# A change to a kernel

A Trainium2 kernel in raw Bass. Each change is traced through the code before it is run; then its result is given, and at the end why.

## The inputs

From the reference program:

~~~python
D_MODEL = 2048
BATCH = 1
SEQ = 256
DEPTH = 2
N_MIXERS = 4
HEAD_DIM = 128
GROUP_WIDTH = D_MODEL // N_MIXERS
MIX_WIDTH = N_MIXERS * GROUP_WIDTH
N_HEADS = GROUP_WIDTH // HEAD_DIM
Q_BLOCK = 128
ROPE_THETA = 10000.0
RMS_EPS = 1e-6
NEG_INF = -1e30
CMP_LEN = 32
CMP_STRIDE = 16
CMP_HIDDEN = HEAD_DIM
SEL_LEN = 64
SEL_TOPN = 16
WINDOW = 512
FORCED_BONUS = 1e6
MLA_Q_RANK = 384
MLA_KV_RANK = 128
MLA_NOPE = 128
MLA_ROPE = 64
MLA_V = 128
IN_WIDTH = sum(width for _, width in IN_SPLITS)
DEPTH_2 = 1
HEAD_DIM_2 = 64
A_HEADS = 8
A_WIDTH = A_HEADS * HEAD_DIM_2
DILATED_PAIRS = ((128, 1), (512, 4), (2048, 16))
B_WIDTH = 512
CONV_WIDTH = 31
C_Q_HEADS = 16
C_KV_HEADS = 2
C_WIDTH = C_Q_HEADS * HEAD_DIM_2
C_WINDOW = 128
MIX_WIDTH_2 = A_WIDTH + B_WIDTH + C_WIDTH
IN_WIDTHS = (A_WIDTH, A_WIDTH, A_WIDTH,
             B_WIDTH, B_WIDTH,
             C_WIDTH, C_KV_HEADS * HEAD_DIM_2, C_KV_HEADS * HEAD_DIM_2)
IN_WIDTH_2 = sum(IN_WIDTHS)
BLOCK = 128
EPS = 1e-6
def setup_inputs(seed=0):
    out = dict(first_inputs(seed))
    for name, value in second_inputs(seed + 1).items():
        if name != "x":
            out[name + "_2"] = value
    return out
def setup_inputs(seed=0):
    import zlib
    import numpy as np
    out = dict(_drawn_inputs(seed))
    spreads = {}
    factors = {'nsa_cmp_pos_k': 22.356,
     'nsa_cmp_pos_v': 6.719,
     'mla_q_norm_g': 8.0,
     'mla_kv_norm_g': 7.518,
     'norm1_g_2': 8.0,
     'a_q_g_2': 8.0,
     'a_k_g_2': 8.0,
     'conv_b_2': 25.149,
     'conv_ln_g_2': 45.393,
     'conv_ln_b_2': 43.131,
     'c_q_g_2': 8.0,
     'c_k_g_2': 8.0,
     'c_sinks_2': 149.316,
     'norm2_g_2': 6.082}
    for name, (base, spread) in spreads.items():
        noise = np.random.default_rng([zlib.crc32(name.encode()), seed]).standard_normal(out[name].shape)
        drawn = base * np.exp(spread * noise) if base else spread * noise
        out[name] = jnp.asarray(drawn.astype(out[name].dtype))
    for name, factor in factors.items():
        out[name] = (out[name] * factor).astype(out[name].dtype)
    return out
~~~

## The kernel

This version passes the check below. Parts that the changes do not touch are left out, as marked.

~~~python
from contextlib import ExitStack
import numpy as np
import concourse.bass as bass
from concourse import mybir
P = 128
F32 = mybir.dt.float32
F32R = mybir.dt.float32r
BF16 = mybir.dt.bfloat16
ALU = mybir.AluOpType
ACT = mybir.ActivationFunctionType
AX = mybir.AxisListType.X
LAYERS = 2
DM = 2048
T = 256
TB = T // P
KT = DM // P
# ... lines 17 to 19 left out
HD = 128
# ... lines 21 to 28 left out
GN = 512
RAW_SLOTS = 4
# ... lines 31 to 36 stand in the diff
    ("nsa_cmp_sel", ((2560, 512),), "t"),
    ("nsa_q", ((2048, 512),), "t"),
# ... lines 39 to 47 left out
    ("fox_gate", ((5392, 512),), "t"),
    ("mla_gate", ((6480, 512),), "t"),
# ... lines 50 to 57 stand in the diff
    ("a_q", ((0, 512),), "t"),
    ("a_k", ((512, 512),), "t"),
# ... lines 60 to 64 left out
        self.weight, self.pieces, self.kts, self.layout = weight, pieces, kts, layout
        self.pair, self.operand, self.ktiles, self.first, self.last = pair, operand, ktiles, first, last
# ... lines 67 to 76 left out
def with_compress_units(slots):
    units = [Unit("cmp_w1", tuple((c, HD) for c in range(0, 4 * HD, HD)), (2 * j, 2 * j + 1), "cmp", None, "cmp",
                  CMP_STRIDE, j == 0, j == CMP_STRIDE // 2 - 1) for j in range(CMP_STRIDE // 2)]
    for first, slot in zip((0, SLOT_UNITS), CMP_SLOTS):
        slots[slot] = [u for pair in zip(slots[slot], units[first:first + SLOT_UNITS]) for u in pair]
    return slots
def output_slots():
    units = [output_unit("w_out", g, pair, 7) for g in range(DM // GN) for pair in range(8)]
    units[6].after_mid = NG * 2
    return slots_of(units)
def output_slots_2():
# ... lines 88 to 90 left out
    slots = [[unit(0, 4), unit(0, 5)], [], [unit(1, 4), unit(1, 5)], [unit(0, 6)], [unit(0, 7), unit(1, 6)], [],
             [unit(1, 7), unit(0, 2), unit(0, 3)], [unit(1, 2), unit(1, 3), unit(0, 0), unit(0, 1)],
             [unit(1, 0), unit(1, 1), rest[0], rest[1]]]
    slots[6][1].after_mid = 21
    slots[7][2].after_mid = 22
    slots[8][2].after_mid = 23
# ... lines 97 to 99 left out
LAYER_SLOTS = with_compress_units(slots_of(input_units("w_in", GROUPS))) + output_slots()
# ... lines 101 to 103 left out
SLOTS_2 = slots_of(input_units("w_in_2", GROUPS_2)) + output_slots_2()
# ... lines 105 to 111 left out
def pages(base):
    kb = 1024
    at, off = {}, base
# ... lines 115 to 130 left out
    off = -(-off // OPERAND_ALIGN) * OPERAND_ALIGN
# ... lines 132 to 174 left out
    off = common_end
# ... lines 176 to 202 left out
    off = common_end
# ... lines 204 to 210 left out
def build(nc, d, out):
    with ExitStack() as ctx:
# ... lines 213 to 216 left out
        def sem(name):
            return ctx.enter_context(nc.semaphore(name))
# ... lines 219 to 225 left out
        ident = sb("ident", [P, P])
# ... lines 227 to 238 left out
        sq_sums, rstd = cols(16), cols(16)
        norm_g = cols(16)
        x_sums, x_rstd = cols(TB), cols(TB)
# ... lines 242 to 251 left out
        hid_pos = cols(2)
# ... lines 253 to 256 left out
        gq_c, gk_c, gq_a, gk_a = cols(1), cols(1), cols(1), cols(1)
# ... lines 258 to 262 left out
        xn, y = sb("xn", [P, DM]), sb("y", [P, TB, DM])
# ... lines 264 to 268 left out
        w_uq, post_g = sb("w_uq", [P, 3, 768]), sb("post_g", [P, DM])
# ... lines 270 to 282 left out
        bias = sb("bias", [P, 512])
# ... lines 284 to 294 left out
        xn2 = sb("xn2", [P, DM])
        prob2, probT2 = sb("prob2", [P, 1536]), sb("probT2", [P, 1536])
        tmp2 = sb("tmp2", [P, TB, 512])
        cqn, aqn, akn = sb("cqn", [P, TB, 512]), sb("aqn", [P, TB, 512]), sb("akn", [P, TB, 512])
        cqT, ckT, ckn, cv = sb("cqT", [P, 4, T]), sb("ckT", [P, 2, T]), sb("ckn", [P, TB, 2, P]), sb("cv", [P, TB, 128])
# ... lines 300 to 310 left out
        xn3 = sb("xn3", [P, DM])
        silu, act_a = sb("silu", [P, TB, 512]), sb("act", [P, TB, 512])
        psum = ctx.enter_context(nc.psum_tensor("psum", [P, 8, 512], F32))
        acc = [psum[:, 0:2, :], psum[:, 2:4, :]]
        accf = [a.rearrange("p b c -> p (b c)") for a in acc]
        st = psum[:, 4:8, :].rearrange("p b c -> p (b c)")
        all_banks = psum[:, :, :].rearrange("p b c -> p (b c)")
        raw_loaded = [sem(f"raw_loaded{i}") for i in range(RAW_SLOTS)]
        hi_done = sem("hi_done")
        lo_done = sem("lo_done")
        unit_used = sem("unit_used")
        stage_done = sem("stage_done")
        act_mid_done = sem("act_mid_done")
        dve_mid_done = sem("dve_mid_done")
        named = {}
        def s(name):
            if name not in named:
                named[name] = sem(name)
# ... lines 329 to 335 stand in the diff
        w2_loaded = sem("w2_loaded")
        bias_loaded = sem("bias_loaded")
        post_g_loaded = sem("post_g_loaded")
        block2_loads = sem("block2_loads")
        out_stored = sem("out_stored")
        norm_g_loaded = sem("norm_g_loaded")
        ffn_high = sem("ffn_high")
# ... lines 343 to 352 left out
        BIAS_GROUPS = [g for g, (_, _, layout) in enumerate(GROUPS) if layout == "t"]
# ... lines 354 to 375 left out
        for slot in LAYER_SLOTS:
            for unit in slot:
                row = list(loads_before[-1])
# ... lines 379 to 390 left out
        wait_passed = {name: sem(f"{name}_wait_passed") for name in ("sp", "pe", "act", "dve", "pool")}
# ... lines 392 to 401 left out
        def split_high(place, n, unit):
            act = nc.scalar
            act.wait_ge(raw_loaded[n % RAW_SLOTS], pieces_loaded(place, n))
            act.wait_ge(unit_used, place.units + n + 1)
            k = len(unit.kts)
            act.activation(wh[:, n % SPLIT_SLOTS, 0:k, 0:unit.n], raw[:, n % RAW_SLOTS, 0:k, 0:unit.n],
                           ACT.Copy).then_inc(hi_done, 1)
        def split_low(place, n, unit):
            dve = nc.vector
            dve.wait_ge(hi_done, place.units + n + 1)
            k = len(unit.kts)
            dve.tensor_tensor(out=wl[:, n % SPLIT_SLOTS, 0:k, 0:unit.n], in0=raw[:, n % RAW_SLOTS, 0:k, 0:unit.n],
                              in1=wh[:, n % SPLIT_SLOTS, 0:k, 0:unit.n].bitcast(F32),
                              op=ALU.subtract).then_inc(lo_done, 1)
        def multiply(place, n, unit, operand=None):
# ... lines 417 to 461 left out
        def act_mid(place, h, units, mid):
            act = nc.scalar
            act.wait_ge(unit_used, SPLIT_SLOTS + place.units + units)
            act.wait_ge(stage_done, place.slots + h + 2)
            stand_alone(act, "act")
            mid()
            act.drain().then_inc(act_mid_done, 1)
        def dve_mid(place, h, units, mid):
            dve = nc.vector
            dve.wait_ge(unit_used, SPLIT_SLOTS + place.units + units)
            dve.wait_ge(stage_done, place.slots + h + 2)
            stand_alone(dve, "dve")
            mid()
            dve.drain().then_inc(dve_mid_done, 1)
# ... lines 476 to 537 left out
        def over(ap, m):
            return ap.unsqueeze(1).to_broadcast([ap.shape[0], m, ap.shape[1]])
# ... lines 540 to 550 left out
        def dve_rope(src, dst, tmp, cos, sin, m, half, parts=P):
# ... lines 552 to 577 left out
        def pool_rstd(count, name, parts, sums=sq_sums, rstd=rstd):
            pool = nc.gpsimd
            pool.wait_ge(s(name + "_sums"), count)
            stand_alone(pool, "pool")
            for part, width in parts:
                pool.tensor_scalar(out=sums[:, part], in0=sums[:, part], scalar1=1.0 / width, scalar2=EPS,
                                   op0=ALU.mult, op1=ALU.add).then_inc(s(name + "_ms"), 1)
            pool.wait_ge(s(name + "_ms"), count * len(parts))
            stand_alone(pool, "pool")
            lo_, hi_ = min(part.start for part, _ in parts), max(part.stop for part, _ in parts)
# ... lines 588 to 594 stand in the diff
                for ct in tiles:
# ... lines 596 to 605 left out
                eng.drain()
                if eng is not nc.vector and j:
# ... lines 608 to 640 stand in the diff
            return nc.vector.scalar_tensor_tensor(out=xl[:, kt, :], in0=src, scalar=norm_g[:, kt:kt + 1],
                                                  in1=xh[:, kt, :].bitcast(F32), op0=ALU.mult, op1=ALU.subtract)
        def act_operand(place, name, part):
            nc.scalar.wait_ge(s(name + "_turned"), PARTS * (place.once - 1) + part + 1)
            for kt in (2 * part, 2 * part + 1):
                ins = x_high(kt, all_banks[:, x_column(kt):x_column(kt) + T])
            ins.then_inc(s(name + "_high"), 1)
        def dve_operand(place, name, part):
            nc.vector.wait_ge(s(name + "_high"), PARTS * (place.once - 1) + part + 1)
# ... lines 650 to 675 stand in the diff
            for j in range(4):
# ... lines 677 to 680 left out
        def act_mix_high(place, name, hi, kt0, bank):
            nc.scalar.activation(hi[:, kt0:kt0 + 4, :].rearrange("p k t -> p (k t)"),
                                 st[:, bank * 512:bank * 512 + 1024], ACT.Copy).then_inc(s(name + "_mix_high"), 1)
        def dve_mix_low(place, name, hi, lo, kt0, bank):
            nc.vector.wait_ge(s(name + "_mix_high"), place.once)
# ... lines 686 to 707 left out
        def _(sp):
# ... lines 709 to 720 stand in the diff
            for slot in SLOTS_2:
# ... lines 722 to 736 left out
            sp.wait_ge(out_stored, 16 * 4)
        @block.gpsimd
        def _(pool):
            def load(dst, src, signal):
                pool.dma_start(dst, src, allow_slow_non_contiguous=True).then_inc(signal, 16)
# ... lines 742 to 748 stand in the diff
                def mat(name):
                    return d[name][bass.ds(l, 1), :, :].rearrange("a k n -> (a k) n")
# ... lines 751 to 773 stand in the diff
                pool.wait_ge(s("pre_operand"), PARTS * place.once)
                load(norm_g, d["norm_gains"][bass.ds(l + 1, 1), :, :].rearrange("a p t -> (a p) t"), norm_g_loaded)
                pool_rstd(place.once, "mla", [(slice(2 * tb + i, 2 * tb + i + 1), width) for tb in range(TB)
                                              for i, width in ((0, 384), (1, 128))])
                for i in range(1, len(BIAS_GROUPS)):
                    pool.wait_ge(dve_mid_done, place.slots + 2 * BIAS_GROUPS[i - 1] + 3)
# ... lines 780 to 784 left out
            def head_rstd(name, n):
                pool_rstd(1, name, [(slice(0, n), 64)])
            pool.wait_ge(act_mid_done, place.slots + 1)
            pool.wait_ge(dve_mid_done, place.slots + 1)
            pool.wait_ge(stage_done, place.slots + 1)
# ... lines 790 to 797 left out
            pool.wait_ge(s("first2_turned"), PARTS)
            load(conv_raw[0:TAPS, :], d["conv_w_2"][0, :, :], block2_loads)
# ... lines 800 to 807 stand in the diff
            head_rstd("aq2", 16)
# ... lines 809 to 813 left out
            with pool.Fori(0, 2) as i:
                for g in range(2):
                    pool.wait_ge(dve_mid_done, down_place(i).slots + g + 2)
                    pool.dma_start(out[:, bass.ds(i * (2 * GN) + g * GN, GN)].rearrange("(b p) n -> p b n", p=P),
                                   x[:, :, bass.ds(i * (2 * GN) + g * GN, GN)]).then_inc(out_stored, 16)
        @block.tensor
        def _(pe):
# ... lines 821 to 829 stand in the diff
                    for j in range(4):
# ... lines 831 to 836 left out
                    pe.wait_ge(layer_loads, 16 * LAYER_LOADS * place.once)
# ... lines 838 to 864 left out
                def nsa_compress_hidden():
                    n_rows = 2 * CMP_ROWS
                    for i in range(2):
                        for half in range(2):
                            part = cmp_sum[0:n_rows, (2 * half + i) * HD:(2 * half + i + 1) * HD]
# ... lines 870 to 872 left out
                    for i in range(2):
                        for half in range(2):
                            part = cmp_sum[0:n_rows, (2 * half + i) * HD:(2 * half + i + 1) * HD]
# ... lines 876 to 988 left out
                }
# ... lines 990 to 1001 stand in the diff
                    ins = pe.transpose(st[:, 1536 + j * TAPS:1536 + (j + 1) * TAPS],
                                       conv_raw[0:TAPS, j * P:(j + 1) * P], ident[0:TAPS, 0:TAPS])
                return ins
            def turn_c_keys():
# ... lines 1006 to 1010 left out
            def turn_pairs(src, bank):
                for j in range(4):
                    for tb in range(TB):
                        ins = pe.transpose(st[:, bank * 512 + j * T + tb * P:bank * 512 + j * T + (tb + 1) * P],
                                           src[:, tb, j * P:(j + 1) * P], ident[:, :])
                return ins
# ... lines 1017 to 1047 left out
            def c_scores(group, first):
                return small_scores(cqT, lambda j: ckT[:, group, :], first, c_mask)
# ... lines 1050 to 1059 left out
                                    stop=j == 3)
                return ins
# ... lines 1062 to 1076 stand in the diff
                14: turn_probs2, 15: lambda: both(lambda: turn_pairs(aqn, 0), lambda: c_values(1, 4)),
                16: lambda: both(lambda: turn_pairs(akn, 0), lambda: turn_pairs(o_c[1], 2)),
# ... lines 1079 to 1081 left out
                25: lambda: turn_final_x(range(0, 8)), 27: lambda: turn_final_x(range(8, EARLY_KT)),
            }
# ... lines 1084 to 1098 stand in the diff
                pl = ffn_place(i)
# ... lines 1100 to 1111 left out
            for i in range(2):
                pl = down_place(i)
                for g in range(2):
                    for j, unit in enumerate(down_units(g)):
                        if i == 0 and g == 0 and unit.kts[0] == FFN_KT - 4:
                            pe.wait_ge(act_mid_done, down_place(0).slots + 1)
                            pe.wait_ge(dve_mid_done, down_place(0).slots + 1)
# ... lines 1119 to 1123 left out
        def _(act):
# ... lines 1125 to 1133 stand in the diff
                        n += 1
# ... lines 1135 to 1144 stand in the diff
                        for i, (a, b) in enumerate(((0, 384), (384, 512))):
                            act.activation(st[:, tb * 512 + a:tb * 512 + b], c[:, tb, a:b], ACT.Square,
                                           accum_out=sq_sums[:, 2 * tb + i:2 * tb + i + 1])
                    act.drain().then_inc(s("mla_sums"), 1)
                def latents_turned():
                    act.wait_ge(layer_loads, 16 * LAYER_LOADS * place.once)
# ... lines 1151 to 1200 left out
                def output_squares(g):
                    for tb in range(TB):
                        act.activation(st[:, tb * GN:(tb + 1) * GN], acc[g % 2][:, tb, :], ACT.Square,
                                       accum_out=den[:, 2 * g + tb:2 * g + tb + 1])
# ... lines 1205 to 1207 left out
                slots_with_mids(place, LAYER_SLOTS, {
# ... lines 1209 to 1229 left out
                    29: lambda: output_squares(0), 31: lambda: output_squares(1), 33: lambda: output_squares(2),
# ... lines 1231 to 1240 stand in the diff
                squares(pair, n)
                act.drain().then_inc(s(name + "_squares"), 1)
            def turned_scaled(dst, gain):
                act.activation(dst, st[:, 0:dst.free_size()], ACT.Copy, scale=gain)
# ... lines 1245 to 1261 left out
            def conv_silu():
                for ct in range(4):
                    act.activation(conv_sq[:, ct, :], conv_y[:, ct, :], ACT.Silu, scale=ln_g[:, ct:ct + 1],
                                   bias=ln_b[:, ct:ct + 1])
            def conv_high():
                act.activation(mh2[:, 4:8, :], conv_sq[:, :, :], ACT.Copy).then_inc(s("conv_high2"), 1)
            def flat(t):
                return t.rearrange("p a b -> p (a b)")
            def final_x_high(kts):
                act.wait_ge(norm_g_loaded, 16 * (LAYERS + 2))
# ... lines 1272 to 1274 left out
            def last_x_high():
                for part in range(2):
                    act.wait_ge(s("second3_turned"), part + 1)
# ... lines 1278 to 1280 left out
            units = gate_up_units()
            def first_ffn_splits():
# ... lines 1283 to 1293 stand in the diff
                9: lambda: (head_squares("cq12", 0, 512), conv_input()),
                10: lambda: (act_mix_high(place, "c0", mh2, 8, 2), turned_scaled(flat(cqT[:, :, :]), gq_c)),
# ... lines 1296 to 1307 left out
            def act_turned(i):
# ... lines 1309 to 1315 stand in the diff
                pl = ffn_place(i)
                for n, unit in enumerate(units):
                    if not (first and n < SLOT_UNITS):
                        split_high(pl, n, unit)
# ... lines 1320 to 1326 stand in the diff
                        act_mid(pl, 0, FFN_SLOT_ENDS[0], nothing if first else lambda: act_turned(i))
                    elif n == 11:
# ... lines 1329 to 1346 left out
        def _(dve):
            def tt(out_, in0, in1, op):
                return dve.tensor_tensor(out=out_, in0=in0, in1=in1, op=op)
            def flat(t):
                return t.rearrange("p a b -> p (a b)")
            dve.sem_inc(lo_done, RAW_SLOTS)
            dve.sem_inc(dve_mid_done, 1)
            dve.memset(one, 1.0)
            dve.memset(minus_one, -1.0)
# ... lines 1356 to 1367 stand in the diff
                        n += 1
# ... lines 1369 to 1377 stand in the diff
                    total += BIAS_DMAS[i]
                    bias_after[g] = total
                def biased(g, parts):
                    dve.wait_ge(bias_loaded, 16 * ((place.once - 1) * BIAS_TOTAL + bias_after[g]))
                    dve_evacuate_biased(g % 2, parts)
                def features(pair, dst):
                    tt(dst[:, :, :], accf[pair].rearrange("p (h t) -> p h t", h=H), over(rstd_rows[:, :], H), ALU.mult)
                    return dve.drain()
# ... lines 1386 to 1392 stand in the diff
                    for tb in range(TB):
# ... lines 1394 to 1405 left out
                def compressed_blocks():
                    dve.tensor_copy(rope_in_m[:, :, 0:4, :].rearrange("p b h c -> p b (h c)"),
                                    st[:, 1024:1536].rearrange("p (b n) -> p b n", b=TB))
                    dve.wait_ge(s("cmp_high"), place.once)
# ... lines 1410 to 1476 left out
                def sb_softplus():
                    dve.wait_ge(s("sb_softplus"), place.once)
# ... lines 1479 to 1492 left out
                def gate(name, g):
# ... lines 1494 to 1496 left out
                    dve.wait_ge(s(name + "_gate_silu"), place.once)
                    tt(o[:, :, :], o[:, :, :], gate_silu[:, :, :], ALU.mult)
                def low(name, kt0):
                    dve_mix_low(place, name, mh, ml, kt0, 0)
# ... lines 1501 to 1518 stand in the diff
                    3: keys_and_compressed_tokens, 4: compressed_blocks, 5: nsa_queries,
# ... lines 1520 to 1536 left out
                    29: lambda: output_group(0), 31: lambda: output_group(1), 33: lambda: output_group(2),
# ... lines 1538 to 1544 stand in the diff
            done = [0]
            def head_sums(name, n):
                m = TB * n // 64
                dve.wait_ge(s(name + "_squares"), 1)
                dve.tensor_reduce(out=sq_sums[:, 0:m].rearrange("p (b h) -> p b h", b=TB),
                                  in_=tmp2[:, :, 0:n].rearrange("p b (h c) -> p b h c", c=64), axis=AX, op=ALU.add)
                dve.drain().then_inc(s(name + "_sums"), 1)
            def head_scale(name, pair, n, dst):
                m = TB * n // 64
                dve.wait_ge(s(name + "_rstd"), 1)
                for tb in range(TB):
                    part = rstd[:, tb * m // 2:(tb + 1) * m // 2]
                    dve.tensor_scalar(out=part, in0=part, scalar1=x_rstd[:, tb:tb + 1], scalar2=None, op0=ALU.mult)
                dve.drain()
                for tb in range(TB):
                    tt(dst(tb), acc[pair][:, tb, 0:n].rearrange("p (h c) -> p h c", c=64),
                       bc(rstd[:, tb * m // 2:(tb + 1) * m // 2], 64), ALU.mult)
            def row_scaled(dst, src):
# ... lines 1563 to 1577 stand in the diff
                return lambda tb: t[:, tb, :].rearrange("p (h c) -> p h c", c=64)
# ... lines 1579 to 1630 left out
            def add_output(*groups):
                for g in groups:
# ... lines 1633 to 1640 stand in the diff
                    x_low(kt, st[:, (kt - kts[0]) * T:(kt - kts[0] + 1) * T])
            units = gate_up_units()
            def first_ffn_splits():
# ... lines 1644 to 1651 stand in the diff
                8: lambda: dve_copy_half(probT2),
                9: lambda: (head_sums("cq12", 512), small_out(o_c[0], 4), dve_taps(9),
                            head_scale("cq12", 0, 512, split_heads(cqn))),
                10: lambda: (dve_mix_low(place, "c0", mh2, ml2, 8, 2), dve_taps(10)),
# ... lines 1656 to 1671 left out
            def last_x_low():
                for part in range(2):
                    dve.wait_ge(s("second3_high"), 3 + part)
# ... lines 1675 to 1677 left out
            def act_low(i):
                dve.wait_ge(ffn_high, i)
# ... lines 1680 to 1686 stand in the diff
            def ffn_step(i, first):
# ... lines 1688 to 1702 left out
            def down_out(i, g):
                part = slice((2 * i + g) * GN, (2 * i + g + 1) * GN)
# ... lines 1705 to 1766 left out
    gains = np.concatenate([given["pre_norm_g"], given["norm1_g_2"], given["norm2_g_2"]])
# ... lines 1768 to 1777 left out
~~~

## The check

Each version is built for the chip and then run in the instruction-level simulator with its race detector on. The run must end, and the outputs must be finite and agree with the reference within bounds. A version can fail by a data race, a semaphore race, a deadlock, NaN or inf, wrong values, a read of memory that it has not written, or a refusal by the build. The simulator fills memory that was never written with NaN and refuses most reads of bytes that still belong to an earlier tile. The race detector takes semaphore waits and drains, with what follows from them, as order. Queue order serves between TensorE's matmuls and transposes, except in the row-tile case below; on another engine it does not order a compute instruction's write after an earlier compute instruction's read, whatever the distance. It also counts as data races, when nothing orders them, two engines on one PSUM bank and 32-partition quadrant, reads included; two matmuls from different row tiles of one tiling mode into one bank and quadrant; and two Pool instructions in which different Q7 cores both read or both write the same 16 partitions, the cores being counted from each operand's start partition. A wait on an engine's compute instruction covers its earlier compute instructions. Most reads of SBUF or PSUM bytes last written under another tensor's name are refused, padding included.

## Change 1, to the kernel above

~~~diff
--- before.py
+++ after.py
@@ -31,6 +31,7 @@
 SPLIT_SLOTS = 4
 SLOT_UNITS = 4
 PARTS = 8
+BLOCKS = 4
 OPERAND_ALIGN = 2048
 GROUPS = (
     ("mla_c", ((5904, 512),), "t"),
@@ -50,8 +51,8 @@
 )
 NG = len(GROUPS)
 GROUPS_2 = (
+    ("c_q0", ((2560, 512),), "t"),
     ("c_kv", ((3584, 256),), "t"),
-    ("c_q0", ((2560, 512),), "t"),
     ("b_u", ((1536, 512),), "t"),
     ("b_gate", ((2048, 512),), "t"),
     ("c_q1", ((3072, 512),), "t"),
@@ -329,7 +330,7 @@
             return named[name]
         consts_loaded = sem("consts_loaded")
         masks_loaded = sem("masks_loaded")
-        x_loaded = [sem(f"x_loaded{tb}") for tb in range(TB)]
+        x_loaded = [sem(f"x_loaded{b}") for b in range(BLOCKS)]
         ident_loaded = sem("ident_loaded")
         x_ready = sem("x_ready")
         layer_loads = sem("layer_loads")
@@ -588,7 +589,8 @@
             pool.tensor_tensor(out=rstd[:, lo_:hi_], in0=sums[:, lo_:hi_],
                                in1=minus_half.to_broadcast([P, hi_ - lo_]), op=ALU.pow).then_inc(s(name + "_rstd"), 1)
         def pool_norm(place, name):
-            pool_rstd(place.once, name, [(slice(0, TB), DM)], x_sums, x_rstd)
+            pool_rstd(TB * (place.once - 1) + 1, name, [(slice(0, 1), DM)], x_sums, x_rstd)
+            pool_rstd(TB * place.once, name, [(slice(1, TB), DM)], x_sums, x_rstd)
         DVE_TILES, POOL_TILES = (0, 1, 2), (3,)
         def conv_taps(eng, tiles, a, b):
             for j in range(a, b):
@@ -608,33 +610,31 @@
                     for ct in tiles:
                         eng.tensor_tensor(out=conv_y[:, ct, :], in0=conv_y[:, ct, :],
                                           in1=conv_sq[:, 2 * (j % 2) + ct % 2, :], op=ALU.add)
-        def act_norm(name, scratch, x_updates):
+        def wait_x(eng, name, updates, b):
+            if name == "pre" and updates == 0:
+                eng.wait_ge(x_loaded[b], 16)
+            else:
+                eng.wait_ge(x_ready, BLOCKS * (updates - 1) + b + 1)
+        def act_norm(name, scratch, updates, tb):
             act = nc.scalar
-            for tb in range(TB):
-                act.wait_ge(x_ready, x_updates + tb + 1)
-                act.activation(scratch[:, :], x[:, tb, :], ACT.Square, accum_out=x_sums[:, tb:tb + 1])
-                last = act.drain()
-            last.then_inc(s(name + "_sums"), 1)
-        def turn_x(tb, kts, dst, col0):
+            for b in range(BLOCKS):
+                wait_x(act, name, updates, b)
+            act.activation(scratch[:, :], x[:, tb, :], ACT.Square, accum_out=x_sums[:, tb:tb + 1])
+            act.drain().then_inc(s(name + "_sums"), 1)
+        def turn_x(kts, dst, col0):
             for kt in kts:
-                c = col0 + (kt - kts[0]) * T + tb * P
-                ins = nc.tensor.transpose(dst[:, c:c + P], x[:, tb, kt * P:(kt + 1) * P], ident[:, :])
-                if tb == TB - 1 and kt % 2:
+                for tb in range(TB):
+                    c = col0 + (kt - kts[0]) * T + tb * P
+                    ins = nc.tensor.transpose(dst[:, c:c + P], x[:, tb, kt * P:(kt + 1) * P], ident[:, :])
+                if kt % 2:
                     yield ins
         EARLY_KT = 12
         def x_column(kt):
-            return 1024 + (kt if kt < EARLY_KT else kt - EARLY_KT) * T
-        def pe_turn_first(name, x_updates):
-            pe = nc.tensor
-            for tb in range(TB):
-                pe.wait_ge(x_ready, x_updates + tb + 1)
-                for ins in turn_x(tb, range(EARLY_KT), all_banks, 1024):
-                    ins.then_inc(s(name + "_turned"), 1)
-        def pe_turn_rest(place, name):
-            nc.tensor.wait_ge(s(name + "_operand"), PARTS * (place.once - 1) + 2)
-            for tb in range(TB):
-                for ins in turn_x(tb, range(EARLY_KT, KT), all_banks, 1024):
-                    ins.then_inc(s(name + "_turned"), 1)
+            return 2048 + kt % 8 * T
+        def pe_turn_block(name, updates, b):
+            wait_x(nc.tensor, name, updates, b)
+            for ins in turn_x(range(4 * b, 4 * b + 4), all_banks, x_column(4 * b)):
+                ins.then_inc(s(name + "_turned"), 1)
         def x_high(kt, src):
             return nc.scalar.activation(xh[:, kt, :], src, ACT.Copy, scale=norm_g[:, kt:kt + 1])
         def x_low(kt, src):
@@ -650,26 +650,38 @@
             for kt in (2 * part, 2 * part + 1):
                 ins = x_low(kt, all_banks[:, x_column(kt):x_column(kt) + T])
             ins.then_inc(s(name + "_operand"), 1)
-        def act_first(place, name, gains, units):
-            nc.scalar.wait_ge(norm_g_loaded, 16 * gains)
+        def act_first(place, name, updates, scratch, units):
+            nc.scalar.wait_ge(norm_g_loaded, 16 * (updates + 1))
             split_high(place, 0, units[0])
+            if updates:
+                split_high(place, 1, units[1])
             act_operand(place, name, 0)
-            for n in range(1, SLOT_UNITS):
+            if not updates:
+                split_high(place, 1, units[1])
+            act_operand(place, name, 1)
+            for n in range(2, PARTS):
+                if n >= 6:
+                    act_norm(name, scratch, updates, n - 6)
+                split_high(place, n, units[n])
                 act_operand(place, name, n)
-                split_high(place, n, units[n])
-            for part in range(SLOT_UNITS, PARTS):
-                act_operand(place, name, part)
-        def dve_first(place, name, gains, units):
-            nc.vector.wait_ge(norm_g_loaded, 16 * gains)
-            for n in range(SLOT_UNITS):
+        def dve_first(place, name, updates, units, update, last_group):
+            nc.vector.wait_ge(norm_g_loaded, 16 * (updates + 1))
+            split_low(place, 0, units[0])
+            update(0)
+            update(1)
+            dve_operand(place, name, 0)
+            for n in range(1, PARTS):
+                if n == 2:
+                    update(2)
+                elif n == 5:
+                    last_group()
+                    update(3)
                 split_low(place, n, units[n])
                 dve_operand(place, name, n)
-            for part in range(SLOT_UNITS, PARTS):
-                dve_operand(place, name, part)
-        def pe_first_operand(place, name, n):
-            if n == 1:
-                pe_turn_rest(place, name)
-            if n < KT // 2:
+        def pe_first_operand(place, name, n, updates):
+            if n < PARTS:
+                for b in {0: (0, 1), 2: (2,), 5: (3,)}.get(n, ()):
+                    pe_turn_block(name, updates, b)
                 nc.tensor.wait_ge(s(name + "_operand"), PARTS * (place.once - 1) + n + 1)
         def pe_turn_mix(o, bank):
             pe = nc.tensor
@@ -709,12 +721,16 @@
             def layer_src(l):
                 return lambda unit, c0, w: weight_src(unit, l, c0, w)
             sp.dma_start(ident[:, :], d["c_ident"]).then_inc(ident_loaded, 16)
-            for tb in range(TB):
-                sp.dma_start(x[:, tb, :], d["x"][0, tb * P:(tb + 1) * P, :]).then_inc(x_loaded[tb], 16)
-            with sp.Fori(0, LAYERS) as l:
+            def load_x(b):
+                cols_ = slice(b * GN, (b + 1) * GN)
+                sp.dma_start(x[:, :, cols_], d["x"][0].rearrange("(b p) n -> p b n", p=P)[:, :, cols_])\
+                    .then_inc(x_loaded[b], 16)
+            for l in range(LAYERS):
                 place, n = in_layer(l), 0
                 for slot in LAYER_SLOTS:
                     for unit in slot:
+                        if l == 0 and n < BLOCKS:
+                            load_x(n)
                         load_unit(sp, place, n, unit, layer_src(l))
                         n += 1
             place, n = after(0, 0), 0
@@ -742,7 +758,7 @@
             load(norm_g, d["norm_gains"][0, :, :], norm_g_loaded)
             for dst, name in CONSTS[:POOL_CONSTS]:
                 load(dst, d[name], masks_loaded)
-            with pool.Fori(0, LAYERS) as l:
+            for l in range(LAYERS):
                 place = in_layer(l)
                 def row(name):
                     return d[name][bass.ds(l, 1), :]
@@ -751,23 +767,23 @@
                 pool.wait_ge(act_mid_done, place.slots + 1)
                 pool.wait_ge(dve_mid_done, place.slots + 1)
                 pool.wait_ge(stage_done, place.slots + 1)
+                def load_bias(i):
+                    off = 0
+                    for c0, w in GROUPS[BIAS_GROUPS[i]][1]:
+                        load(bias[:, off:off + w], row("b_in")[:, c0:c0 + w].to_broadcast([P, w]), bias_loaded)
+                        off += w
+                load_bias(0)
                 load(q_norm, row("mla_q_norm_g").rearrange("a (t p) -> p (a t)", p=P), layer_loads)
                 load(kv_norm, row("mla_kv_norm_g").rearrange("a (t p) -> p (a t)", p=P), layer_loads)
                 load(forget_b, row("fox_forget_bias").to_broadcast([P, 4]), layer_loads)
                 for i, c0 in enumerate((0, 512, 3852, 4364)):
                     load(col_bias[:, 4 * i:4 * i + 4],
                          row("b_in")[:, c0:c0 + 512].rearrange("a (t p) -> p (a t)", p=P), layer_loads)
+                pool.wait_ge(s("pre_turned"), PARTS * place.once)
                 load(w_uq[:, :, :], mat("mla_w_uq").rearrange("(t p) n -> p t n", p=P), layer_loads)
                 load(w_ukv[:, :], mat("mla_w_ukv"), layer_loads)
-                def load_bias(i):
-                    off = 0
-                    for c0, w in GROUPS[BIAS_GROUPS[i]][1]:
-                        load(bias[:, off:off + w], row("b_in")[:, c0:c0 + w].to_broadcast([P, w]), bias_loaded)
-                        off += w
-                load_bias(0)
                 load(w2[:, 0, :], mat("nsa_cmp_w2_k"), w2_loaded)
                 load(w2[:, 1, :], mat("nsa_cmp_w2_v"), w2_loaded)
-                pool.wait_ge(s("pre_turned"), PARTS * place.once)
                 load(pos_in[0:CMP_LEN, 0, :], mat("nsa_cmp_pos_k"), layer_loads)
                 load(pos_in[0:CMP_LEN, 1, :], mat("nsa_cmp_pos_v"), layer_loads)
                 pool_norm(place, "pre")
@@ -800,8 +816,8 @@
             pool_norm(place, "first2")
             pool.wait_ge(s("first2_operand"), PARTS)
             load(norm_g, d["norm_gains"][LAYERS + 1, :, :], norm_g_loaded)
+            head_rstd("cq02", 16)
             head_rstd("ck2", 4)
-            head_rstd("cq02", 16)
             head_rstd("cq12", 16)
             pool.wait_ge(s("conv_h2"), 1)
             conv_taps(pool, POOL_TILES, 0, 8)
@@ -821,9 +837,8 @@
             pe.sem_inc(unit_used, SPLIT_SLOTS)
             pe.sem_inc(stage_done, 1)
             pe.wait_ge(ident_loaded, 16)
-            with pe.Fori(0, LAYERS) as l:
+            for l in range(LAYERS):
                 place = in_layer(l)
-                pe_turn_first("pre", TB * (place.once - 1))
                 def mla_turn_latents():
                     pe.wait_ge(consts_loaded, 16 * N_CONSTS)
                     pe.wait_ge(masks_loaded, 16 * POOL_CONSTS)
@@ -990,12 +1005,11 @@
                 n = 0
                 for h, slot in enumerate(LAYER_SLOTS):
                     for unit in slot:
-                        pe_first_operand(place, "pre", n)
+                        pe_first_operand(place, "pre", n, l)
                         multiply(place, n, unit)
                         n += 1
                     pe_stage(place, h, stages.get(h, nothing))
             place = after(0, 0)
-            pe_turn_first("first2", TB * LAYERS)
             def turn_conv_weights():
                 pe.wait_ge(block2_loads, 16 * BLOCK2_LOADS)
                 for j in range(4):
@@ -1062,15 +1076,14 @@
             def turn_probs2():
                 return pe_transpose_probs(prob2)
             def turn_final_x(kts):
-                for tb in range(TB):
-                    for ins in turn_x(tb, kts, st, 0):
-                        pass
+                for ins in turn_x(kts, st, 0):
+                    pass
                 return ins
             def both(first, second):
                 first()
                 return second()
             stages2 = {
-                1: turn_conv_weights, 2: turn_c_keys, 4: lambda: turn_pairs(cqn, 0), 5: lambda: c_scores(0, 0),
+                1: turn_conv_weights, 2: lambda: turn_pairs(cqn, 0), 4: turn_c_keys, 5: lambda: c_scores(0, 0),
                 6: turn_probs2, 7: lambda: both(lambda: c_scores(0, 4), lambda: c_values(0, 0)), 8: turn_probs2,
                 9: lambda: both(lambda: turn_pairs(u, 0), lambda: c_values(0, 4)), 10: lambda: both(lambda: turn_pairs(cqn, 0), lambda: turn_pairs(o_c[0], 2)),
                 11: lambda: c_scores(1, 0), 12: turn_probs2, 13: lambda: both(lambda: c_scores(1, 4), lambda: c_values(1, 0)),
@@ -1084,15 +1097,14 @@
             n = 0
             for h, slot in enumerate(SLOTS_2):
                 for unit in slot:
-                    pe_first_operand(place, "first2", n)
+                    pe_first_operand(place, "first2", n, LAYERS)
                     multiply(place, n, unit, "mix2" if unit.operand == "mix" else None)
                     n += 1
                 pe_stage(place, h, stages2.get(h, nothing))
             def turn_last_x():
-                pe.wait_ge(x_ready, TB * (LAYERS + 2))
-                for tb in range(TB):
-                    for ins in turn_x(tb, range(EARLY_KT, KT), st, 0):
-                        ins.then_inc(s("second3_turned"), 1)
+                wait_x(pe, "second3", LAYERS + 1, 0)
+                for ins in turn_x(range(EARLY_KT, KT), st, 0):
+                    ins.then_inc(s("second3_turned"), 1)
             def turn_act():
                 return pe_turn_mix(act_a, 0)
             def ffn_step(i, first):
@@ -1125,9 +1137,12 @@
             act.sem_inc(act_mid_done, 1)
             for dst, name in CONSTS[POOL_CONSTS:]:
                 act.dma_start(dst, d[name]).then_inc(consts_loaded, 16)
+            act.wait_ge(ident_loaded, 16)
+            act.activation(hid_pos, ident[:, 0:2], ACT.Copy)
             def slots_with_mids(place, slots, mids, ahead=nothing):
-                n = len(slots[0])
-                for h in range(1, len(slots)):
+                act_mid(place, 0, len(slots[0]), mids.get(0, nothing))
+                n = len(slots[0]) + len(slots[1])
+                for h in range(2, len(slots)):
                     done = n
                     for unit in slots[h]:
                         split_high(place, n, unit)
@@ -1135,10 +1150,9 @@
                     act_mid(place, h - 1, done, mids.get(h - 1, nothing))
                 ahead()
                 act_mid(place, len(slots) - 1, n, mids.get(len(slots) - 1, nothing))
-            with act.Fori(0, LAYERS) as l:
+            for l in range(LAYERS):
                 place = in_layer(l)
-                act_first(place, "pre", place.once, LAYER_SLOTS[0])
-                act_norm("pre", xn, TB * (place.once - 1))
+                act_first(place, "pre", l, xn, LAYER_SLOTS[0] + LAYER_SLOTS[1])
                 def latent_squares():
                     act.wait_ge(s("latents"), place.once)
                     for tb in range(TB):
@@ -1231,10 +1245,9 @@
                     35: lambda: output_squares(3),
                 })
             place = after(0, 0)
-            act_first(place, "first2", LAYERS + 1, SLOTS_2[0])
-            act_norm("first2", xn2, TB * LAYERS)
+            act_first(place, "first2", LAYERS, xn2, SLOTS_2[0] + SLOTS_2[1])
             def squares(pair, n):
-                act.wait_ge(s("first2_rstd"), 1)
+                act.wait_ge(s("first2_rstd"), TB)
                 for tb in range(TB):
                     act.activation(tmp2[:, tb, 0:n], acc[pair][:, tb, 0:n], ACT.Square, scale=x_rstd[:, tb:tb + 1])
             def head_squares(name, pair, n):
@@ -1283,11 +1296,11 @@
                 for n in range(SLOT_UNITS):
                     split_high(ffn_place(0), n, units[n])
             slots_with_mids(place, SLOTS_2, {
-                1: lambda: (head_squares("ck2", 0, 128),
+                1: lambda: (head_squares("cq02", 0, 512),
                             act.activation(flat(conv_wT[:, :, :]), st[:, 1536:1536 + 4 * TAPS], ACT.Copy)),
-                2: lambda: turned_scaled(flat(ckT[:, :, :]), gk_c),
-                3: lambda: head_squares("cq02", 1, 512),
-                4: lambda: turned_scaled(flat(cqT[:, :, :]), gq_c),
+                2: lambda: turned_scaled(flat(cqT[:, :, :]), gq_c),
+                3: lambda: head_squares("ck2", 1, 128),
+                4: lambda: turned_scaled(flat(ckT[:, :, :]), gk_c),
                 5: lambda: softmax("c00", True), 6: lambda: act_copy_half(probT2),
                 7: lambda: (conv_gate_sigmoid(), softmax("c04", True)),
                 8: lambda: act_copy_half(probT2),
@@ -1309,7 +1322,7 @@
                 act.activation(flat(ah[:, :, :])[:, bass.ds((i - 1) * 1024, 1024)], st[:, 0:1024], ACT.Copy)\
                     .then_inc(ffn_high, 1)
             def gate_part():
-                act.wait_ge(s("second3_rstd"), 1)
+                act.wait_ge(s("second3_rstd"), TB)
                 for tb in range(TB):
                     act.activation(silu[:, tb, :], acc[0][:, tb, :], ACT.Silu, scale=x_rstd[:, tb:tb + 1])
             def ffn_step(i, first):
@@ -1320,7 +1333,8 @@
                     if n == SLOT_UNITS and first:
                         last_x_high()
                     elif n == SLOT_UNITS + 1 and first:
-                        act_norm("second3", xn3, TB * (LAYERS + 1))
+                        for tb in range(TB):
+                            act_norm("second3", xn3, LAYERS + 1, tb)
                     elif n == 3 and not first:
                         act_mid(pl, -1, 0, nothing)
                     elif n == 7:
@@ -1356,12 +1370,29 @@
             dve.memset(eps, EPS)
             dve.memset(minus_half, -0.5)
             dve.drain()
-            for tb in range(TB):
-                dve.wait_ge(x_loaded[tb], 16)
-                dve.sem_inc(x_ready, 1)
+            def update_x(layers):
+                def update(b):
+                    if layers:
+                        dve.wait_ge(s("post_rstd"), layers)
+                        cols_ = slice(b * GN, (b + 1) * GN)
+                        for tb in range(TB):
+                            ins = dve.scalar_tensor_tensor(out=x[:, tb, cols_], in0=y[:, tb, cols_],
+                                                           scalar=rstd[:, tb:tb + 1], in1=x[:, tb, cols_],
+                                                           op0=ALU.mult, op1=ALU.add)
+                        ins.then_inc(x_ready, 1)
+                return update
+            def output_part(g):
+                tt(y[:, :, g * GN:(g + 1) * GN], acc[g % 2], over(post_g[:, g * GN:(g + 1) * GN], TB), ALU.mult)
+            def last_group(layers):
+                def group():
+                    if layers:
+                        output_part(3)
+                        dve.drain()
+                return group
             def slots_with_mids(place, slots, mids, ahead=nothing):
-                n = len(slots[0])
-                for h in range(1, len(slots)):
+                dve_mid(place, 0, len(slots[0]), mids.get(0, nothing))
+                n = len(slots[0]) + len(slots[1])
+                for h in range(2, len(slots)):
                     done = n
                     for unit in slots[h]:
                         split_low(place, n, unit)
@@ -1369,9 +1400,9 @@
                     dve_mid(place, h - 1, done, mids.get(h - 1, nothing))
                 ahead()
                 dve_mid(place, len(slots) - 1, n, mids.get(len(slots) - 1, nothing))
-            with dve.Fori(0, LAYERS) as l:
+            for l in range(LAYERS):
                 place = in_layer(l)
-                dve_first(place, "pre", place.once, LAYER_SLOTS[0])
+                dve_first(place, "pre", l, LAYER_SLOTS[0] + LAYER_SLOTS[1], update_x(l), last_group(l))
                 bias_after = {}
                 total = 0
                 for i, g in enumerate(BIAS_GROUPS):
@@ -1386,7 +1417,7 @@
                 def latents():
                     dve.wait_ge(consts_loaded, 16 * N_CONSTS)
                     dve.wait_ge(masks_loaded, 16 * POOL_CONSTS)
-                    dve.wait_ge(s("pre_rstd"), place.once)
+                    dve.wait_ge(s("pre_rstd"), TB * place.once)
                     biased(0, [(0, 512, c[:, :, :])])
                     dve.drain().then_inc(s("latents"), 1)
                     dve.wait_ge(s("mla_rstd"), place.once)
@@ -1501,18 +1532,12 @@
                 def output_group(g):
                     dve.wait_ge(s("y_squares"), 4 * (place.once - 1) + g + 1)
                     dve.wait_ge(post_g_loaded, 16 * place.once)
-                    tt(y[:, :, g * GN:(g + 1) * GN], acc[g % 2], over(post_g[:, g * GN:(g + 1) * GN], TB), ALU.mult)
+                    output_part(g)
                 def close_layer():
                     dve.wait_ge(s("y_squares"), 4 * place.once)
                     dve.tensor_reduce(out=sq_sums[:, 0:2], in_=den.rearrange("p (g b) -> p b g", b=TB), axis=AX,
                                       op=ALU.add)
                     dve.drain().then_inc(s("post_sums"), 1)
-                    output_group(3)
-                    dve.drain()
-                    dve.wait_ge(s("post_rstd"), place.once)
-                    for tb in range(TB):
-                        dve.scalar_tensor_tensor(out=x[:, tb, :], in0=y[:, tb, :], scalar=rstd[:, tb:tb + 1],
-                                                 in1=x[:, tb, :], op0=ALU.mult, op1=ALU.add).then_inc(x_ready, 1)
                 slots_with_mids(place, LAYER_SLOTS, {
                     1: latents,
                     2: positions_and_row_factors,
@@ -1538,7 +1563,7 @@
                     35: close_layer,
                 })
             place = after(0, 0)
-            dve_first(place, "first2", LAYERS + 1, SLOTS_2[0])
+            dve_first(place, "first2", LAYERS, SLOTS_2[0] + SLOTS_2[1], update_x(LAYERS), last_group(LAYERS))
             dve.memset(conv_h[:, :, 0:PAD], 0.0)
             taps_at = {9: 2, 10: 6, 11: 5, 12: 6, 13: 5, 14: 5, 15: 2}
             assert sum(taps_at.values()) == TAPS
@@ -1563,15 +1588,18 @@
                 for tb in range(TB):
                     dve.tensor_scalar(out=dst[:, tb, :], in0=src[:, tb, :], scalar1=x_rstd[:, tb:tb + 1], scalar2=None,
                                       op0=ALU.mult)
-            def kv_group():
+            def first_queries():
                 dve.wait_ge(block2_loads, 16 * BLOCK2_LOADS)
-                dve.wait_ge(s("first2_rstd"), 1)
+                dve.wait_ge(s("first2_rstd"), TB)
                 dve.tensor_scalar(out=neg_sinks, in0=sinks, scalar1=-1.0, scalar2=None, op0=ALU.mult)
                 for g in (gq_c, gq_a):
                     dve.tensor_scalar(out=g, in0=g, scalar1=SCALE2, scalar2=None, op0=ALU.mult)
+                head_sums("cq02", 512)
+                head_scale("cq02", 0, 512, split_heads(cqn))
+            def kv_group():
                 head_sums("ck2", 128)
-                row_scaled(cv, acc[0][:, :, 128:256])
-                head_scale("ck2", 0, 128, lambda tb: ckn[:, tb, :, 0:64])
+                row_scaled(cv, acc[1][:, :, 128:256])
+                head_scale("ck2", 1, 128, lambda tb: ckn[:, tb, :, 0:64])
                 dve.drain()
                 dve.tensor_copy(ckn[:, :, :, 64:128], ckn[:, :, :, 0:64])
             def split_heads(t):
@@ -1633,8 +1661,7 @@
                     cols_ = slice(g * GN, (g + 1) * GN)
                     tt(x[:, :, cols_], acc[g % 2], x[:, :, cols_], ALU.add)
             def last_output():
-                for tb in range(TB):
-                    tt(x[:, tb, 3 * GN:], acc[1][:, tb, :], x[:, tb, 3 * GN:], ALU.add).then_inc(x_ready, 1)
+                tt(x[:, :, 3 * GN:], acc[1], x[:, :, 3 * GN:], ALU.add).then_inc(x_ready, 1)
             def final_x_low(kts, count):
                 dve.wait_ge(s("second3_high"), count)
                 for kt in kts:
@@ -1644,8 +1671,7 @@
                 for n in range(SLOT_UNITS):
                     split_low(ffn_place(0), n, units[n])
             slots_with_mids(place, SLOTS_2, {
-                1: kv_group,
-                3: lambda: (head_sums("cq02", 512), head_scale("cq02", 1, 512, split_heads(cqn))),
+                1: first_queries, 3: kv_group,
                 5: lambda: (sinks_max("c00", 0), row_scaled(u, acc[0]), sinks_sum("c00")),
                 6: lambda: dve_copy_half(probT2),
                 7: lambda: (sinks_max("c04", 4), small_out(o_c[0], 0), conv_gate(), sinks_sum("c04")),
@@ -1680,7 +1706,7 @@
                 part = bass.ds((i - 1) * 1024, 1024)
                 tt(flat(al[:, :, :])[:, part], st[:, 0:1024], flat(ah[:, :, :])[:, part].bitcast(F32), ALU.subtract)
             def up_part():
-                dve.wait_ge(s("second3_rstd"), 1)
+                dve.wait_ge(s("second3_rstd"), TB)
                 for tb in range(TB):
                     dve.scalar_tensor_tensor(out=act_a[:, tb, :], in0=acc[1][:, tb, :], scalar=x_rstd[:, tb:tb + 1],
                                              in1=silu[:, tb, :], op0=ALU.mult, op1=ALU.mult)
~~~

### Trace

1. The diff, hunk by hunk.
- `BLOCKS = 4` is added; `GROUPS_2` swaps `c_q0` and `c_kv`, so c_q0 uses `acc[0]` and c_kv `acc[1]`.
- `x_loaded` becomes four semaphores, one per 512-column block.
- `pool_norm` is split into two `pool_rstd` calls, one per row block.
- `wait_x`, `act_norm`, `turn_x`, `x_column` and `pe_turn_block` change: PSUM columns 2048 to 4095, new `x_ready` thresholds.
- `act_first`, `dve_first` and `pe_first_operand` interleave eight units with eight operand parts, x updates and norms.
- SP loads x by blocks; every layer `Fori` becomes a Python loop.
- Pool moves `load_bias(0)` earlier, and `w_uq`, `w_ukv`, `w2` behind `pre_turned`; the `head_rstd` order is swapped.
- PE drops `pe_turn_first`; `stages2` swaps 2 and 4; `turn_last_x` waits through `wait_x`.
- ACT writes `hid_pos` from `ident`; the slot loops start at 2; rstd waits become `TB`; the second3 norm calls `act_norm` per tb.
- DVE gets `update_x`, `output_part`, `last_group`; `close_layer` loses its update; `last_output` becomes one instruction with one increment.

2. PSUM in the first operand. Block 0 uses kt 0 to 3, columns 2048 to 3071, banks 4 and 5. Block 1 uses banks 6 and 7, block 2 banks 4 and 5, block 3 banks 6 and 7. Can block 2 overwrite unread tiles? PE turns it at n=2, after `wait_ge(..._operand, ...+2)` at n=1. Parts 0 and 1 are kt 0 to 3, read by ACT and then by DVE. Block 3 at n=5 follows operand 5, so parts 2 and 3 are consumed, and part 5 lives in bank 5. One part is exactly one bank, so PE never writes the bank that is being read. This closes.

3. Turned counts. `if kt % 2: yield ins` gives two increments per block and eight per layer, which equals `PARTS`. A yield follows both tb transposes of its kt. ACT's part p waits for p+1. This agrees.

4. Cycle check in the first eight units, layer 1. ACT splits units 0 and 1, then waits for turned 9. PE waits for `x_ready` 1 and 2, which DVE gives in `update(0)` and `update(1)` after `split_low(0)`. DVE then waits for high 9. At n=5 DVE runs `last_group` and `update(3)`, and PE waits for `x_ready` 4 there. ACT's part 5 needs only turned 6 of the layer, from block 2. ACT's norm at n=6 waits for `x_ready` 4, already due. `split_high(4)` needs unit 0 used, which needs operand 1. No cycle appears.

5. `acc[1]` read late by `output_part(3)`. Does the next layer's group 1 overwrite it? Unit 8 follows PE's wait for operand 8 at n=7. DVE signals that after `last_group`, which drains. The wait covers the read. Closed.

6. Longer life of `y` and `post_g`. The pool loads of `w_uq` and `w2` now follow `pre_turned` = 8 per layer, reached only after PE saw all four updates. The page addresses, and the block-2 loads in lines 790 to 797, are left out, so aliasing cannot be judged there.

7. Norm split. ACT signals `pre_sums` once per tb, so 1 and 2 in layer 0, 3 and 4 in layer 1. Pool waits for `TB * (place.once - 1) + 1` and `TB * place.once`; its `_ms` waits match at one part each. Pool touches `x_sums[:, 0:1]` while ACT writes column 1, which is disjoint. Readers wait for `TB * place.once`. This holds.

8. Swapped groups. Mid 1 produces cqn and stage 2 transposes it; mid 3 produces ckn and stage 4 transposes it; scores start at stage 5. Pool's `head_rstd("cq02", 16)` precedes `ck2`, matching DVE's order. `acc[1]` is named in `row_scaled` and `head_scale`. `gq_c` is scaled in mid 1 before ACT's mid 2. Sound.

9. Now `x_ready` from start to end. The former DVE load loop with `sem_inc(x_ready, 1)` is gone. `update_x(0)` gives nothing. `update_x(1)` gives one increment per block, since `ins.then_inc(x_ready, 1)` stands outside the tb loop: 1, 2, 3, 4. `update_x(2)` in first2 gives 5 to 8. `last_output` is `tt(x[:, :, 3 * GN:], acc[1], ...).then_inc(x_ready, 1)`, giving 9. `add_output` shows its add without an increment.

10. Who waits for more? In `turn_last_x`, `wait_x(pe, "second3", LAYERS + 1, 0)` is 4*2+0+1 = 9, which is met. Then `range(12, 16)` yields twice, matching `part + 1` in `last_x_high`.

11. ACT at n = 5 of the first FFN step calls `act_norm("second3", xn3, LAYERS + 1, tb)`. Its `for b in range(BLOCKS): wait_x(act, name, updates, b)` asks for 9, 10, 11 and 12. The name is not `pre`, so the `x_ready` branch applies. The semaphore stands at 9. Could unseen lines add three? The old count was 2 + 2*2 + 2 = 8, exactly the old `TB * (LAYERS + 2)` of `turn_last_x`, so unchanged hidden lines added nothing up to that point. The later `down_out` depends on `act_a`, which depends on `second3_rstd`, which depends on these very squares. Nothing can raise `x_ready` to 10.

12. Consequence. ACT stops at `x_ready >= 10`; `second3_sums` is never signalled, Pool never gives `second3_rstd`, `up_part` on DVE waits for `TB`, and PE and SP stop behind them.

13. The remaining new access is ACT's `hid_pos` write from `ident`, which follows `ident_loaded`; the constant's later writer is left out. `update(b)` reads x blocks loaded by DMA, ordered through PE's `x_loaded` wait, turned and high.

14. Weighing. The printed lines show orderly PSUM reuse, sums and updates, while the second3 wait is four per update against a final update that signals once. That shortage holds on every schedule. The forecast is a hang at the first FFN step, with a race through unseen aliasing only a lesser possibility.

Verdict before the run: it deadlocks (chance of passing: 3 in 100).

### Result

The version deadlocked.

~~~text
DeadlockException: Deadlock detected!
simulate(): machine quiescent with 31 timeline(s) still parked — deadlock:
  core 0 I-13578: parked on SemWait { wait: SyncWait { sync_type: semaphore, id: 117, ant_name: Some("x_ready"), wait_mode: sem_ge_imm, wait_value: Some(10), wait_reg: None }, receive_overhead_ns: 4 }
  core 0 I-1534: parked on SemWait { wait: SyncWait { sync_type: semaphore, id: 105, ant_name: Some("lo_done"), wait_mode: sem_ge_reg, wait_value: None, wait_reg: Some("SP_tmp_1531") }, receive_overhead_ns: 0 }
  core 0 I-16173: parked on SemWait { wait: SyncWait { sync_type: semaphore, id: 104, ant_name: Some("hi_done"), wait_mode: sem_ge_imm, wait_value: Some(407), wait_reg: None }, receive_overhead_ns: 7 }
  core 0 I-2311: parked on SemWait { wait: SyncWait { sync_type: semaphore, id: 164, ant_name: Some("second3_sums"), wait_mode: sem_ge_imm, wait_value: Some(1), wait_reg: None }, receive_overhead_ns: 8 }
  core 0 I-9859: parked on SemWait { wait: SyncWait { sync_type: semaphore, id: 105, ant_name: Some("lo_done"), wait_mode: sem_ge_imm, wait_value: Some(411), wait_reg: None }, receive_overhead_ns: 29 }
[cut]
~~~

## Trying a fix

Step 11 found it: the ACT wait at I-13578 asks `x_ready` for 10, but `last_output` leaves 9. Pool's I-2311 awaits `second3_sums` 1 behind it; the message is cut. The second3 norm must count one increment, as `turn_last_x` does.

~~~diff
--- before.py
+++ after.py
@@ -616,7 +616,7 @@
             else:
                 eng.wait_ge(x_ready, BLOCKS * (updates - 1) + b + 1)
-        def act_norm(name, scratch, updates, tb):
+        def act_norm(name, scratch, updates, tb, blocks=BLOCKS):
             act = nc.scalar
-            for b in range(BLOCKS):
+            for b in range(blocks):
                 wait_x(act, name, updates, b)
             act.activation(scratch[:, :], x[:, tb, :], ACT.Square, accum_out=x_sums[:, tb:tb + 1])
@@ -1335,5 +1335,5 @@
                     elif n == SLOT_UNITS + 1 and first:
                         for tb in range(TB):
-                            act_norm("second3", xn3, LAYERS + 1, tb)
+                            act_norm("second3", xn3, LAYERS + 1, tb, 1)
                     elif n == 3 and not first:
                         act_mid(pl, -1, 0, nothing)
~~~

With one block, both second3 norms wait for 9, the increment of the last DVE update of x, which also covers the earlier adds on that engine. Two `second3_sums` signals then meet Pool's split waits, and the readers' `TB` is reached. The pre and first2 norms keep four blocks. The risk is a fault in the FFN or wrong values that the hang hid; the printed counts make that less likely than a pass. Chance of passing: 80 in 100.

The patched version passed the check.

The run confirms that the hang is gone and that no second fault hid behind it in the simulator; a chip run was not made. The patch cures the fault and gives up nothing of the change. "must count one increment" is too strong: `last_output` could instead signal four times after its addition. The forecast's two split waits rest partly on Pool's second3 call, which stands in left-out lines.

## Why change 1 failed

The deciding rule comes from the code: a `wait_ge` passes only if the increments reach its number, and a helper that asks for one count more per block needs its producers to raise the semaphore by that many in all, in one increment or in several. Before the change the counts agreed: 2+2·2+2 = 8, and the last norm waited for 7 and 8. A chip would hang too: the Trainium skill's page "Debugging Trainium Hangs" names unsatisfiable semaphore waits as a cause.

The trace in hindsight. The forecast was right, and by the true cause; steps 9 and 11 decided it.

Step 12 is false in one detail: "`up_part` on DVE waits for `TB`". DVE likely never gets that far; it is likely parked in `split_low` for the seventh FFN unit, since ACT stops after the sixth. Pool's stop on `second3_sums` is as the step says.

Steps 6 and 13 left aliasing of `y` and `post_g` and the later writer of `hid_pos` open because those lines are left out. The patched version keeps both, so the check does not object to them. Step 11 inferred from the old count that the hidden lines add no increments up to that point, which the message bears out.

To carry over. When a change regroups the increments of a shared semaphore, recount the total at each producer and compare it with every consumer's threshold, above all where one final producer signals once but a generic helper waits per block.
